# A change to a kernel

A Trainium2 kernel in raw Bass. Each change is traced through the code before it is run; then its result is given, and at the end why.

## The inputs

From the reference program:

~~~python
D_MODEL = 2048
BATCH = 1
SEQ = 256
DEPTH = 2
DEC_BATCH = 1
DEC_SEQ = 64
PAST_LEN = 512
CHUNK = 64
QBLOCK = 128
HEAD_DIM = 64
MIX_WIDTH = D_MODEL
GROUP_WIDTH = MIX_WIDTH // 4
A_HEADS = GROUP_WIDTH // HEAD_DIM
A_KV_HEADS = 2
A_WINDOW = 128
A_WIN_CHUNKS = A_WINDOW // CHUNK
B_HEADS = 4
B_QK_DIM = 64
B_V_DIM = GROUP_WIDTH // B_HEADS
C_HEADS = 8
C_Q_RANK = 384
C_KV_RANK = 128
C_NOPE = 64
C_ROPE = 32
C_V_DIM = GROUP_WIDTH // C_HEADS
ROPE_THETA = 10000.0
D_HEADS = 8
D_HEAD_DIM = GROUP_WIDTH // D_HEADS
D_FF = 4 * D_MODEL
PLE_DIM = 256
NORM_EPS = 1e-6
NEG = -1e30
IN_SPLITS = (A_HEADS * HEAD_DIM, A_KV_HEADS * HEAD_DIM, A_KV_HEADS * HEAD_DIM,
             B_HEADS * 2 * B_QK_DIM, B_HEADS * 2 * B_QK_DIM, B_HEADS * B_V_DIM,
             C_Q_RANK, C_KV_RANK, C_ROPE,
             D_HEADS * D_HEAD_DIM, D_HEADS * D_HEAD_DIM, D_HEADS * D_HEAD_DIM, D_HEADS)
IN_WIDTH = sum(IN_SPLITS)
kernel_name = 'hybrid_stream_encoder_step'
~~~

The reference program's inputs, by name, type and shape:

~~~text
x_prompt: float32 [1, 256, 2048]
x_sample: float32 [1, 64, 2048]
p_prompt: float32 [2, 1, 256, 256]
p_sample: float32 [2, 1, 64, 256]
cache_a_k: float32 [2, 1, 128, 2, 64]
cache_a_v: float32 [2, 1, 128, 2, 64]
cache_b_k: float32 [2, 1, 512, 4, 2, 64]
cache_b_v: float32 [2, 1, 512, 4, 128]
cache_c_kv: float32 [2, 1, 512, 128]
cache_c_krope: float32 [2, 1, 512, 32]
cache_d_k: float32 [2, 1, 512, 8, 64]
cache_d_v: float32 [2, 1, 512, 8, 64]
cache_d_logf: float32 [2, 1, 512, 8]
g_mix: float32 [2, 2048]
w_in: float32 [2, 2048, 4392]
a_gq: float32 [2, 64]
a_gk: float32 [2, 64]
a_sinks: float32 [2, 8]
b_gq: float32 [2, 64]
b_gk: float32 [2, 64]
b_lq1: float32 [2, 64]
b_lk1: float32 [2, 64]
b_lq2: float32 [2, 64]
b_lk2: float32 [2, 64]
b_gout: float32 [2, 128]
c_gcq: float32 [2, 384]
c_wq_up: float32 [2, 384, 768]
c_gckv: float32 [2, 128]
c_wkv_up: float32 [2, 128, 1024]
c_gqn: float32 [2, 64]
c_gkn: float32 [2, 64]
c_gqr: float32 [2, 32]
c_gkr: float32 [2, 32]
d_gq: float32 [2, 64]
d_gk: float32 [2, 64]
d_bf: float32 [2, 8]
w_out: float32 [2, 2048, 2048]
g_mlp: float32 [2, 2048]
w_up: float32 [2, 2048, 8192]
w_down: float32 [2, 8192, 2048]
g_ple: float32 [2, 2048]
w_ple: float32 [2, 256, 2048]
w_ple_gate: float32 [2, 2048, 2048]
~~~

## The kernel

This version passes the check below. Parts that the changes do not touch are left out, as marked.

~~~python
import concourse.bass as bass
from concourse import mybir
from contextlib import ExitStack
DM, SEQ, DSEQ, PAST, DEPTH = 2048, 256, 64, 512, 2
TOK = SEQ + DSEQ
CHUNK, WINDOW = 64, 128
HD = 64
ROPE, CQR, CKVR = 32, 384, 128
FF, PLE = 8192, 256
EPS = 1e-6
NEG = -1e30
KB = DM // 128
UK = 2
XW = 256 + 128
RING = 4
FG = FF // DM
W_A, W_B, W_C, W_D = 0, 768, 2304, 2848
CEXT, DEXT = HD + ROPE, HD + 2
KEYS = PAST + DSEQ
ALLK = KEYS + SEQ
T_ID, T_TRI, T_NDA, T_NDB, T_MC, T_MD, T_NDS, T_COS, T_SIN, T_END = (
# ... lines 22 to 25 left out
VOFF, _n = {}, 0
for _name, _w in VECS:
    VOFF[_name] = _n
    _n += _w
VW = _n
GROUPS = "AABBCCDD"
MAPS = 4
def items_of(group):
    return [((0, 1), 0, 128), ((2, 3), 128, 128)] if group == "B" else [((m,), m * HD, HD) for m in range(MAPS)]
ITEMS = [(j, maps, col, w) for j, g in enumerate(GROUPS) for maps, col, w in items_of(g)]
N_ITEMS = len(ITEMS)
N_MAPS = MAPS * len(GROUPS)
def build(nc, I, O):
# ... lines 39 to 42 left out
    with ctx:
        f32r = mybir.dt.float32r
        top = [nc.sbuf_base + (-nc.sbuf_base) % 64]
        def sb(name, shape, dtype=f32, at=None):
            words = 1
            for n in shape[1:]:
                words *= n
            if at is None:
                at = top[0]
                top[0] += 4 * (words + (-words) % 8)
            return nc.alloc_sbuf_tensor_at(name, shape, dtype, offset=at)
        def sem(name):
            return ctx.enter_context(nc.semaphore(name))
        at = top[0]
        x = sb("x", [128, KB, TOK])
        proj_b = sb("proj_b", [128, 3, 1536], at=at)
        early = top[0]
# ... lines 60 to 62 left out
        xw = sb("xw", [128, KB, XW], f32r, early)
        xv = sb("xv", [128, KB, 256], f32r, early + 4 * KB * XW)
        kext = sb("kext", [128, 7, MAPS, CEXT])
# ... lines 66 to 71 stand in the diff
        at = top[0]
        kT = sb("kT", [128, MAPS, ALLK])
        qT = sb("qT", [128, MAPS, TOK])
        vtok = sb("vtok", [128, 7, 256])
        prob = sb("prob", [128, 4, 960])
        probT = sb("probT", [128, 704])
        xhi = sb("xhi", [128, KB, TOK], f32r, at)
        xlo = sb("xlo", [128, KB, TOK], f32r, at + 4 * KB * TOK)
        assert at + 8 * KB * TOK <= top[0]
# ... lines 81 to 87 stand in the diff
        ones = sb("ones", [128, 128])
        eps = sb("eps", [128, 1])
        at = top[0]
        arena = sb("arena", [128, KB * TOK])
        hlo = sb("hlo", [128, KB, TOK], f32r, at)
        proj_d = arena[:, 0:3 * 1544].rearrange("p (t n) -> p t n", t=3)
        plout = arena[:, :].rearrange("p (b n) -> p b n", b=KB)
        otok = sb("otok", [128, 3, 256])
        otmp = sb("otmp", [128, 3, 256])
        flog = sb("flog", [128, 7, 8])
        fcum = sb("fcum", [128, 7, 8])
        fsm = sb("fsm", [128, 8, 24])
# ... lines 100 to 112 left out
        at = top[0]
        proj_ac = sb("proj_ac", [128, 3, 768], at=at)
# ... lines 115 to 122 left out
        sq = prob[:, :, :].rearrange("p a b -> p (a b)")
        ps = ctx.enter_context(nc.psum_tensor("ps", [128, 8, 512], f32))
        psf = ps[:, :, :].rearrange("p b n -> p (b n)")
        ident = table[:, T_ID:T_ID + 128]
        tri = table[:, T_TRI:T_TRI + 128]
        cos = table[:, T_COS:T_COS + 48].rearrange("p (t n) -> p t n", t=3)
        sin = table[:, T_SIN:T_SIN + 48].rearrange("p (t n) -> p t n", t=3)
        def proj(g):
            return proj_ac if g in "AC" else proj_b if g == "B" else proj_d
        def v(name):
            w = dict(VECS)[name]
            return vec[:, VOFF[name]:VOFF[name] + w]
        raw_loaded = [sem(f"raw_loaded{i}") for i in range(RING)]
        unit_used = sem("unit_used")
# ... lines 137 to 139 left out
        wout_added = sem("wout_added")
# ... lines 141 to 155 left out
        proj_copied = sem("proj_copied")
        sq_ready = sem("sq_ready")
        ssq_ready = sem("ssq_ready")
        root_ready = sem("root_ready")
        group_ready = sem("group_ready")
        prep_full = sem("prep_full")
        prep_copied = [sem("prep_copied_act"), sem("prep_copied_dve")]
        ext_ready = sem("ext_ready")
        lat_full = sem("lat_full")
        lat_copied = [sem("lat_copied_act"), sem("lat_copied_dve")]
        fz_ready = sem("fz_ready")
        fz_act = sem("fz_act")
        flog_ready = sem("flog_ready")
        fcum_full = sem("fcum_full")
# ... lines 170 to 178 left out
        out_ready = sem("out_ready")
        out_copied = sem("out_copied")
        job_out = sem("job_out")
        oT_full = sem("oT_full")
        hid_copied = sem("hid_copied")
        mix_loaded = sem("mix_loaded")
        vec_loaded = sem("vec_loaded")
        kc_loaded = sem("kc_loaded")
        vc_loaded = sem("vc_loaded")
        fc_loaded = sem("fc_loaded")
# ... lines 189 to 205 left out
        UNITS, TAIL0 = 408, 108
# ... lines 207 to 218 left out
        CHUNK_AT = {c[0]: c for cs in WIN.values() for c in cs}
        GROUP_OF = {c[0]: g for g, cs in WIN.items() for c in cs}
        N_WIN = len(CHUNK_AT)
        DONE_A, DONE_B, DONE_D, DONE_C = 2, 5, 9, 11
        FILL = {0: {"prep": 7, "copied": 1, "T0": 9, "T1": 7, "T2": 10, "V2": 1, "T3": 9, "V3": 1, "out": 3},
                1: {"prep": 3, "copied": 1, "T0": 8, "T1": 11, "V1": 1, "T2": 10, "V2": 1, "T3": 9, "V3": 1, "out": 3},
                2: {"prep": 8, "copied": 1, "S0": 3, "T0": 12, "V0": 2, "T1": 10, "out": 8},
                3: {"prep": 10, "copied": 1, "S0": 5, "T0": 12, "T1": 14, "V1": 2, "out": 8}}
# ... lines 227 to 234 stand in the diff
            return [(no, u, t) for no, units, _, _, _ in WIN[g] for u in range(units) for t in range(3)]
        AT, OUT_AT = {}, {}
        STREAM = [(no, u) for no, u, t in pieces("A") if t == 0]
        N_UP = len(STREAM)
        N_WU = sum(c[1] for c in CHUNK_AT.values())
        _todo = pieces("B") + pieces("D") + pieces("C")
        for _j, _places in FILL.items():
# ... lines 242 to 245 left out
        assert not _todo and len(STREAM) == N_WU
        for _round, _jobs in enumerate(((4, 5), (6, 7))):
# ... lines 248 to 255 stand in the diff
                    _n += _w
            assert _n == KB * _parts
        assert len(STREAM) == TAIL0
        POS = {unit: i for i, unit in enumerate(STREAM)}
# ... lines 260 to 265 left out
        USED, _n = {}, N_UP
        for _j in range(len(GROUPS)):
# ... lines 268 to 274 stand in the diff
        KEYS_AT = {j: USED[j - 1, "PREP"] + RING if j else RING for j in range(len(GROUPS))}
# ... lines 276 to 284 left out
        NORM = {n: i for i, n in enumerate(["A", "B", "O2", "O3", "C", "L4", "L5", "D"])}
        N_NORM = len(NORM)
# ... lines 287 to 300 left out
        KEXTENT = {"A": HD, "B": HD, "C": CEXT, "D": DEXT}
# ... lines 302 to 306 left out
            return psf[:, (q % 2) * 1024:(q % 2) * 1024 + 960]
# ... lines 308 to 315 stand in the diff
            return cached_keys(g) + DSEQ
        def kdT(j):
            return kT[0:KEXTENT[GROUPS[j]], :, :]
        def kext_of(g):
            w = KEXTENT[g]
            return kext[:, :, :, :].rearrange("p a b c -> p (a b c)")[:, 0:7 * MAPS * w].rearrange(
                "p (t m c) -> p t m c", t=7, m=MAPS)
        def qext_of(g):
            w = KEXTENT[g]
            return qext[:, :, :, :].rearrange("p a b c -> p (a b c)")[:, 0:3 * MAPS * w].rearrange(
                "p (t m c) -> p t m c", t=3, m=MAPS)
# ... lines 327 to 338 left out
        def cached_key_src(j, m, t):
            g = GROUPS[j]
            return kcache[:, t, m * HD:(m + 1) * HD] if g in "AB" else kext_of(g)[:, t, m, :]
# ... lines 342 to 348 stand in the diff
            if g == "A":
# ... lines 350 to 352 left out
        def _(sp):
            def hold(s, value):
                sp.wait_ge(s, value)
                sp.sem_inc(sp_passed, 1)
            def load(l, q4, u, dst_cols, src, tail=False):
# ... lines 358 to 360 left out
                else:
                    sp.wait_ge(unit_used, l * UNITS + 4 * q4 + u + 1)
# ... lines 363 to 515 left out
            def hold(s, value):
                pool.wait_ge(s, value)
                pool.sem_inc(pool_passed, 1)
# ... lines 519 to 545 left out
        KC = [1, 2, 3, 4, 6, 6, 7, 8]
        VC = [1, 2, 3, 4, 4, 4, 5, 6]
        @block.tensor
        def _(pe):
            mm = nc.tensor.matmul
            def hold(s, value):
                pe.wait_ge(s, value)
                pe.sem_inc(pe_passed, 1)
# ... lines 554 to 618 left out
            def w_out_block(l, r, b, part):
# ... lines 620 to 627 left out
                at = POS[f"out{r}", b // per_unit]
# ... lines 629 to 643 left out
            def prep(l, j):
                g = GROUPS[j] if j != "lat" else None
                for i, (what, m) in enumerate(PREP[j]):
# ... lines 647 to 650 left out
                    if what in ("q", "cq", "kn", "ckvn"):
# ... lines 652 to 659 left out
                        tr(ps[0:w, b, s:s + DSEQ], src(2)[0:DSEQ, :]).then_inc(prep_full, 1)
                    else:
                        for t in range(3 if g == "A" else 0, 4):
# ... lines 663 to 680 stand in the diff
                    else:
                        last.then_inc(unit_used, 3)
# ... lines 683 to 698 stand in the diff
                S, K, km = scores(q), KEXTENT[g], (0 if g == "A" else m)
# ... lines 700 to 731 left out
            def weigh_values(l, it):
                j, maps, col, w = ITEMS[it]
# ... lines 734 to 746 left out
            def attention(l, j):
# ... lines 748 to 756 left out
                for i, it in enumerate(its):
                    following = ITEMS[it + 1][1] if it + 1 in its else ()
                    fill(l, j, f"S{i}")
# ... lines 760 to 765 stand in the diff
                        for m in following:
# ... lines 767 to 786 left out
            for k in range(KB):
# ... lines 788 to 791 left out
                tr(ps[:, k % 8, 256:TOK], arena[0:DSEQ, k * 128:(k + 1) * 128]).then_inc(x_full, 1)
            pe.sem_inc(unit_used, RING)
            with pe.Fori(0, DEPTH) as l:
                hold(half_free, l * CHUNKS + 2)
                for no, u, t in pieces("A"):
                    w_in_piece(l, no, u, t)
                    if (no, u, t) == (0, 7, 2):
                        hold(acc_ready, l * 3 + 1)
                        for tile in range(3):
                            last = mm(ps[:, 3, tile:tile + 1], acc[:, tile * 128:(tile + 1) * 128], ones[:, 0:1],
# ... lines 802 to 831 stand in the diff
                    if g in "AB":
                        hold(kc_loaded, 16 * (l * KC[-1] + KC[j]))
# ... lines 834 to 882 left out
        def norm_views(name):
# ... lines 884 to 889 left out
            if name[0] == "L":
                return [(kext[:, :, :, 0:HD], 7, MAPS, HD, 0), (qext[:, :, :, 0:HD], 3, MAPS, HD, 28),
                        (qext[:, :, :, HD:CEXT], 3, MAPS, ROPE, 40)]
            return [(otok[:, :, :].rearrange("p t (h d) -> p t h d", d=128), 3, 2, 128, 0)]
# ... lines 894 to 900 stand in the diff
            if what == "cq":
                return cqT[:, m * TOK:(m + 1) * TOK], ps[:, b, 0:TOK]
# ... lines 903 to 906 left out
            K = KEXTENT[GROUPS[j]]
# ... lines 908 to 916 left out
        def _(act):
            A = nc.scalar.activation
            def halves(l, units):
                for n in units:
                    s = n % RING
                    _, _, nk, ncol, _ = CHUNK_AT[STREAM[n][0]]
                    act.wait_ge(raw_loaded[s], 16 * (l * SLOT + n // RING + 1))
                    act.wait_ge(unit_used, l * UNITS + n + 1)
                    A(whi[:, s, 0:nk * ncol], ring[:, s, 0:nk * ncol], ACT.Copy).then_inc(hi_ready, 1)
            def gain_pass(l):
                halves(l, (0,))
                act.wait_ge(half_free, l * CHUNKS + 2)
                for b in range(KB):
                    A(xw[:, b, 0:TOK], x[:, b, :], ACT.Copy, scale=gains[:, 0, b:b + 1]).then_inc(gained, 1)
                    if b in (2, 5, 8):
                        halves(l, (b // 3 + 1,))
            def upper_halves(l, n, slots=range(RING)):
                for s in slots:
                    act.wait_ge(raw_loaded[s], 16 * (l * SLOT + n + 1))
                    act.wait_ge(unit_used, l * UNITS + RING * n + s + 1)
                    A(whi[:, s, :], ring[:, s, :], ACT.Copy).then_inc(hi_ready, 1)
# ... lines 938 to 940 left out
                    A(t1[:, b % 2, :], t0[:, b % 2, :], ACT.Sigmoid).then_inc(sig_ready, 1)
# ... lines 942 to 954 stand in the diff
                    spans[w] = (min(lo, o), max(hi, o + t * h))
# ... lines 956 to 961 stand in the diff
                    act.wait_ge(prep_full, l * N_PREP + prep_no(j, i) + 1)
                    dst, src = prep_target(j, what, m, i % 4)
                    A(dst, src, ACT.Copy).then_inc(prep_copied[0], 1)
# ... lines 965 to 979 left out
            def attention(l, j):
                its = [i for i, it in enumerate(ITEMS) if it[0] == j]
                halves(l, HALVES.get((j, "copied"), ()))
                exps(l, j, its[0], ITEMS[its[0]][1])
# ... lines 984 to 989 stand in the diff
                    halves(l, HALVES.get((j, f"T{i}"), ()))
# ... lines 991 to 998 left out
                        exps(l, j, it + 1, following)
# ... lines 1000 to 1005 stand in the diff
                halves(l, HALVES.get((j, "out"), ()))
                if j == len(GROUPS) - 1:
                    upper_halves(l, TAIL0 // RING, (0, 1))
                for fb in range(2):
                    act.wait_ge(oT_full, l * 16 + 2 * j + fb + 1)
                    dst = hhi if GROUPS[j] == "D" else hid
                    A(dst[:, 2 * j + fb, :], ps[:, 4 - fb, 0:TOK], ACT.Copy).then_inc(hid_copied, 1)
            act.wait_ge(cleared, 1)
            with act.Fori(0, DEPTH) as l:
# ... lines 1015 to 1019 left out
                act.wait_ge(proj_copied, l * N_WIN + DONE_A)
                norm(l, "A")
                for j, g in enumerate(GROUPS):
                    if j == 2:
                        act.wait_ge(lam_in, l + 1)
                        A(lam[:, 2:4], lam[:, 0:2], ACT.Exp).then_inc(lam_exp, 1)
                        act.wait_ge(proj_copied, l * N_WIN + DONE_B)
                        norm(l, "B", HALVES[2, "prep"][0:1])
                        halves(l, HALVES[2, "prep"][1:])
                    if j == 4:
# ... lines 1030 to 1055 stand in the diff
                    attention(l, j)
# ... lines 1057 to 1073 left out
        def _(dve):
# ... lines 1075 to 1077 left out
            def done(ins):
                count[0] += 1
                ins.then_inc(step, 1)
                dve.wait_ge(step, here[0] + count[0])
            here = [None]
            def mul(out, a, b):
                return V.tensor_tensor(out, a, b, ALU.mult)
            def add(out, a, b):
                return V.tensor_tensor(out, a, b, ALU.add)
# ... lines 1087 to 1117 left out
            def copy_chunk(l, no):
                _, units, nk, ncol, c0 = CHUNK_AT[no]
# ... lines 1120 to 1124 left out
                for t in range(3):
                    if t < 2:
                        dve.wait_ge(proj_full, l * 2 * N_WIN + 2 * no + t + 1)
                    else:
                        dve.wait_ge(unit_used, l * UNITS + POS[no, units - 1] + 1 + RING)
# ... lines 1130 to 1135 left out
                V.scalar_tensor_tensor(out=dst[0:DSEQ, :], in0=src[DSEQ:128, :], scalar=rtok[0:DSEQ, 2:3], in1=dst[0:DSEQ, :],
                                       op0=ALU.mult, op1=ALU.add).then_inc(proj_copied, 1)
            def filled(l, j, place):
# ... lines 1139 to 1141 left out
                for r, b, part in OUT_AT.get((j, place), []):
# ... lines 1143 to 1146 left out
                    if b % OUT_UNIT[r] < OUT_UNIT[r] - 1:
                        dve.wait_ge(wout_full, l * KB // 2 + b // 2 + 1)
# ... lines 1149 to 1167 stand in the diff
                return proj(g)[:, :, a:b].rearrange("p t (h d) -> p t h d", d=d)
            def rope(x1, x2, c, s, a, b):
                mul(a, x2, s)
                done(mul(b, x1, s))
                mul(x1, x1, c)
# ... lines 1173 to 1178 stand in the diff
                    dve.wait_ge(prep_full, l * N_PREP + prep_no(j, i) + 1)
                    dst, src = prep_target(j, what, m, i % 4)
                    V.tensor_copy(dst, src).then_inc(prep_copied[1], 1)
            def bias_and_max(l, j, maps):
                g, hh = GROUPS[j], j % 2
                for m in maps:
# ... lines 1185 to 1203 left out
                    if g == "A":
                        sink = v("a_sinks")[:, q:q + 1].broadcast_to([128, 3])
                        done(V.tensor_tensor(mx[:, q, :], mx[:, q, :], sink, ALU.max))
                        V.tensor_tensor(es[:, q, :], sink, mx[:, q, :], ALU.subtract).then_inc(sink_ready, 1)
                    V.tensor_scalar(sm[:, q, :], mx[:, q, :], -scale_of(g), None, ALU.mult).then_inc(shift_ready, 1)
            def attention(l, j):
                g, hh = GROUPS[j], j % 2
# ... lines 1211 to 1216 stand in the diff
                    following = ITEMS[it + 1][1] if it + 1 in its else ()
# ... lines 1218 to 1237 left out
                        dve.wait_ge(out_ready, l * N_ITEMS + it)
# ... lines 1239 to 1244 stand in the diff
                    o = ps[:, 4, 0:3 * w].rearrange("p (t d) -> p t d", t=3)
# ... lines 1246 to 1251 left out
                    else:
                        done(last)
                        V.tensor_copy(otmp[:, 0, 0:1], otok[:, 0, 0:1]).then_inc(out_copied, 1)
                    filled(l, j, f"V{i}")
                if g == "B":
                    norm(l, f"O{j}")
                    gain(otok[:, :, :].rearrange("p t (h d) -> p t h d", d=128), v("b_gout"), 3, 2, 128).then_inc(job_out, 1)
                else:
                    V.tensor_copy(otmp[:, 0, 1:2], otok[:, 0, 0:1]).then_inc(job_out, 1)
# ... lines 1261 to 1283 left out
            with dve.Fori(0, DEPTH) as l:
# ... lines 1285 to 1299 left out
                gain(heads("A", 512, 640), v("a_gk"), 3, 2, HD).then_inc(group_ready, 1)
                for j, g in enumerate(GROUPS):
                    if j == 2:
# ... lines 1303 to 1307 left out
                        gain(heads("B", 512, 1024), v("b_gk"), 3, 8, HD).then_inc(group_ready, 1)
                    if j == 4:
# ... lines 1310 to 1314 left out
                        a = otmp[:, 0, 0:48].rearrange("p (t n) -> p t n", t=3)
                        b = otmp[:, 0, 48:96].rearrange("p (t n) -> p t n", t=3)
# ... lines 1317 to 1400 stand in the diff
                    prep(l, j)
# ... lines 1402 to 1405 left out
                dve.wait_ge(stored["D"], 16 * N_STORED["D"] * (l + 1))
# ... lines 1407 to 1417 left out
                with dve.Fori(0, FG) as g:
# ... lines 1419 to 1423 left out
                    for c in range(4):
                        for m in range(4):
                            block_done(l, MLP0 + 64 * g + 8 * c, 4 + 8 * g + c, m)
                            ins = V.scalar_tensor_tensor(out=t0[:, m % 2, :], in0=ps[:, 4 * (c % 2) + m, 0:TOK], scalar=0.0,
# ... lines 1428 to 1508 left out
    for tile, first in enumerate((0, 128, PAST)):
# ... lines 1510 to 1519 left out
    arrays, I, O = {}, {}, {}
# ... lines 1521 to 1523 left out
        I[name] = nc.dram_tensor(f"in_{name}", a.shape, mybir.dt.from_np(a.dtype), kind="ExternalInput").ap()
# ... lines 1525 to 1529 left out
~~~

## The check

Each version is built for the chip and then run in the instruction-level simulator with its race detector on. The run must end, and the outputs must be finite and agree with the reference within bounds. A version can fail by a data race, a semaphore race, a deadlock, NaN or inf, wrong values, a read of memory that it has not written, or a refusal by the build. The simulator fills memory that was never written with NaN and refuses most reads of bytes that still belong to an earlier tile.

## Change 1, to the kernel above

~~~diff
--- before.py
+++ after.py
@@ -66,6 +66,8 @@
         qext = sb("qext", [128, 3, MAPS, CEXT])
         cqT = sb("cqT", [128, 3 * TOK + 64])
         ckvT = sb("ckvT", [128, ALLK])
+        vtok5 = sb("vtok5", [128, 7, 256])
+        assert top[0] <= early + 4 * KB * (XW + 256)
         top[0] = early + 4 * KB * (XW + 256)
         kcache = sb("kcache", [128, 4, 256])
         wlo = sb("wlo", [128, RING, 1024], f32r, top[0] - 4 * RING * 1024)
@@ -81,7 +83,9 @@
         at = top[0]
         ring = sb("ring", [128, RING, 1024])
         rlo = sb("rlo", [128, RING, 1024], f32r, at)
+        at = top[0]
         whi = sb("whi", [128, RING, 1024], f32r)
+        ahead = sb("ahead", [128, 3072], at=at)
         table = sb("table", [128, T_END])
         vec = sb("vec", [128, VW])
         gains = sb("gains", [128, 3, KB])
@@ -227,8 +231,9 @@
         OUT_K = [(0, 8), (8, 12)]
         OUT_PARTS = (2, 1)
         OUT_UNIT = (1, 2)
-        OUT_FILL = {4: {"norm": 4, "lat": 8, "T0": 1, "T1": 1, "T2": 1, "T3": 1},
-                    5: {"lat": 8, "copied": 1, "T0": 2, "T1": 2, "T2": 2, "T3": 1},
+        LAT_AT = {(4, "lat"): 0, (4, "T0"): 1}
+        OUT_FILL = {4: {"norm": 4, "lat": 6, "T0": 2, "T1": 2, "T2": 2, "T3": 2},
+                    5: {"copied": 2, "T0": 3, "T1": 3, "T2": 3, "T3": 3},
                     6: {"norm": 4, "prep": 1, "T0": 1, "T1": 1, "T2": 1, "T3": 1},
                     7: {"prep": 1, "T0": 2, "T1": 2, "T2": 1, "T3": 1}}
         def pieces(g):
@@ -248,8 +253,8 @@
             _n, _parts = 0, OUT_PARTS[_round]
             for _j in _jobs:
                 for _place, _w in OUT_FILL[_j].items():
-                    if _place == "lat":
-                        STREAM += [("lat", 4 * (_j - 4) + i) for i in range(4)]
+                    if (_j, _place) in LAT_AT:
+                        STREAM += [("lat", 4 * LAT_AT[_j, _place] + i) for i in range(4)]
                     OUT_AT[_j, _place] = [(_round, (_n + i) // _parts, (_n + i) % _parts) for i in range(_w)]
                     STREAM += [(f"out{r}", b // OUT_UNIT[r]) for r, b, part in OUT_AT[_j, _place]
                                if part == 0 and b % OUT_UNIT[r] == 0]
@@ -268,7 +273,7 @@
             for _place in ("norm", "lat", "prep", "PREP", "copied", "S0", "T0", "V0", "S1", "T1", "V1",
                            "T2", "V2", "T3", "V3", "PV", "out", "OT"):
                 _n += sum(t == 2 for no, u, t in AT.get((_j, _place), []))
-                _n += 4 * (_place == "lat" and _j in (4, 5))
+                _n += 4 * ((_j, _place) in LAT_AT)
                 _n += sum(part == OUT_PARTS[r] - 1 and b % OUT_UNIT[r] == OUT_UNIT[r] - 1
                           for r, b, part in OUT_AT.get((_j, _place), []))
                 USED[_j, _place] = _n
@@ -308,8 +313,11 @@
         def transposed(it):
             b = 2 * (ITEMS[it][1][-1] % 2)
             return ps[:, b, :], ps[:, b + 1, :]
-        def lat_bank(i):
-            return (3 + i) % 5
+        def lat_bank(hh, i):
+            return 5 + i % 3 if hh else (3 + i) % 5
+        def latent_values(hh):
+            return vtok5 if hh else vtok
+        CUM = ps[:, 4, 448:504]
         def cached_keys(g):
             return WINDOW if g == "A" else PAST
         def samples(g):
@@ -342,7 +350,7 @@
         def values(j, col, w, t):
             g, hh = GROUPS[j], j % 2
             if g == "C":
-                return vtok[:, t, col:col + w]
+                return latent_values(hh)[:, t, col:col + w]
             if t < 4:
                 return vtok[:, t, 0:HD] if g == "A" else vtok[:, t, col:col + w]
             tile = {4: 2, 5: 0, 6: 1}[t]
@@ -663,18 +671,18 @@
                             src = kcache[:, t, 0:CKVR] if what == "ckvc" else cached_key_src(j, m, t)
                             last = tr(ps[0:src.shape[1], b, t * 128:(t + 1) * 128], src)
                         last.then_inc(prep_full, 1)
-            def latents(l, j):
-                hh = j - 4
+            def latents(l, hh):
                 hold(pad_cleared, l + 1)
                 a, d = prep_waits(l, "lat", len(PREP["lat"]))
                 hold(prep_copied[0], a)
                 hold(prep_copied[1], d)
                 if hh:
-                    hold(hid_copied, l * 16 + 2 * j)
+                    hold(wout_added, l * 2 * KB + OUT_AT[4, "T0"][0][1])
+                first = 5 * hh
                 w = [unit(l, POS["lat", 4 * hh + k])[:, 0:MAPS * CEXT] for k in range(3)]
                 for t in range(3):
                     for k in range(3):
-                        last = mm(ps[:, t, 0:MAPS * CEXT], cqT[:, k * TOK + t * 128:k * TOK + t * 128 + 128],
+                        last = mm(ps[:, first + t, 0:MAPS * CEXT], cqT[:, k * TOK + t * 128:k * TOK + t * 128 + 128],
                                   w[k], start=(k == 0), stop=(k == 2))
                     if t < 2:
                         last.then_inc(lat_full, 1)
@@ -683,16 +691,37 @@
                 wk = unit(l, POS["lat", 4 * hh + 3])[:, 0:512]
                 for i in range(7):
                     off = i * 128 if i < 5 else KEYS + (i - 5) * 128
-                    if i in (2, 3, 4):
-                        hold(lat_copied[1], l * 12 + 6 * hh + i - 1)
-                    if i == 5:
-                        hold(lat_copied[0], l * 8 + 4 * hh + 1)
-                    if i == 6:
-                        hold(lat_copied[1], l * 12 + 6 * hh + 4)
-                    last = mm(ps[:, lat_bank(i), :], ckvT[:, off:off + 128], wk, start=True, stop=True)
+                    if hh:
+                        if i < 3:
+                            hold(lat_copied[1], l * 12 + 6 + i + 1)
+                        elif i % 2:
+                            hold(lat_copied[0], l * 8 + 4 + (i - 3) // 2 + 1)
+                        else:
+                            hold(lat_copied[1], l * 12 + 6 + 3 + (i - 4) // 2 + 1)
+                    else:
+                        if i in (2, 3, 4):
+                            hold(lat_copied[1], l * 12 + i - 1)
+                        if i == 5:
+                            hold(lat_copied[0], l * 8 + 1)
+                        if i == 6:
+                            hold(lat_copied[1], l * 12 + 4)
+                    last = mm(ps[:, lat_bank(hh, i), :], ckvT[:, off:off + 128], wk, start=True, stop=True)
                     if i < 6:
                         last.then_inc(lat_full, 1)
                 last.then_inc(unit_used, 1)
+                if hh:
+                    hold(lat_copied[0], l * 8 + 8)
+                    hold(lat_copied[1], l * 12 + 12)
+            def cumulate(l):
+                hold(flog_ready, l + 1)
+                hold(fc_loaded, 16 * (l + 1))
+                for tiles in ([0, 1, 2, 3, 4], [5, 6]):
+                    for n, t in enumerate(tiles):
+                        rows = DSEQ if t == 4 else 128
+                        for e in tiles[:n]:
+                            mm(CUM[:, t * 8:(t + 1) * 8], ones[:, :], flog[:, e, :], start=(e == tiles[0]), stop=False)
+                        last = mm(CUM[:, t * 8:(t + 1) * 8], tri[0:rows, :], flog[0:rows, t, :], start=(n == 0), stop=True)
+                last.then_inc(fcum_full, 1)
             def score_map(l, q):
                 j, m = q // MAPS, q % MAPS
                 g = GROUPS[j]
@@ -760,6 +789,10 @@
                     if g == "B":
                         for m in following[0:1]:
                             score_map(l, j * MAPS + m)
+                    if (j, i) == (4, 0):
+                        latents(l, 1)
+                    if (j, i) == (5, 3):
+                        cumulate(l)
                     fill(l, j, f"T{i}")
                     transpose_probs(l, it)
                     if g != "B":
@@ -802,30 +835,18 @@
                                       start=True, stop=True)
                         last.then_inc(rms_summed, 1)
                 for j, g in enumerate(GROUPS):
-                    if j in (5, 6):
-                        hold(hid_copied, l * 16 + 2 * j)
                     if j == 4:
                         fill(l, j, "norm")
                         hold(hid_copied, l * 16 + 2 * j)
                         hold(group_ready, l * 4 + 3)
                         hold(kc_loaded, 16 * (l * KC[-1] + KC[4]))
                         prep(l, "lat")
-                    if g == "C":
-                        latents(l, j)
+                        latents(l, 0)
                         fill(l, j, "lat")
                     if j == 6:
                         fill(l, j, "norm")
-                        hold(flog_ready, l + 1)
-                        hold(fc_loaded, 16 * (l + 1))
-                        for tiles in ([0, 1, 2, 3, 4], [5, 6]):
-                            for n, t in enumerate(tiles):
-                                rows = DSEQ if t == 4 else 128
-                                for e in tiles[:n]:
-                                    mm(ps[:, 0, t * 8:(t + 1) * 8], ones[:, :], flog[:, e, :], start=(e == tiles[0]), stop=False)
-                                last = mm(ps[:, 0, t * 8:(t + 1) * 8], tri[0:rows, :], flog[0:rows, t, :], start=(n == 0), stop=True)
-                        last.then_inc(fcum_full, 1)
                     fill(l, j, "prep")
-                    if j in (1, 2, 3):
+                    if j in (1, 2, 3, 5, 6):
                         hold(hid_copied, l * 16 + 2 * j)
                     if j == 7:
                         hold(split_ready, l * 36 + 2)
@@ -894,7 +915,7 @@
         def sq_views(name):
             out, at = [], 0
             for _, t, h, w, _ in norm_views(name):
-                out.append(sq[:, at:at + t * h * w].rearrange("p (t h d) -> p t h d", t=t, h=h))
+                out.append((ahead if name in ("L5", "D") else sq)[:, at:at + t * h * w].rearrange("p (t h d) -> p t h d", t=t, h=h))
                 at += t * h * w
             return out
         def prep_target(j, what, m, b):
@@ -942,13 +963,12 @@
             def rms_root(l, n, src, dst):
                 act.wait_ge(rms_summed, l * N_RMS + n + 1)
                 A(dst, src, ACT.Sqrt, bias=eps[:, 0:1], scale=1.0 / DM).then_inc(rms_ready, 1)
-            def norm(l, name, beside=()):
-                n = l * N_NORM + NORM[name] + 1
+            def norm_squares(name):
                 for (src, t, h, w, _), dst in zip(norm_views(name), sq_views(name)):
                     last = A(dst, src, ACT.Square)
                 last.then_inc(sq_ready, 1)
-                halves(l, beside)
-                act.wait_ge(ssq_ready, n)
+            def norm_root(l, name):
+                act.wait_ge(ssq_ready, l * N_NORM + NORM[name] + 1)
                 spans = {}
                 for _, t, h, w, o in norm_views(name):
                     lo, hi = spans.get(w, (o, o))
@@ -956,6 +976,34 @@
                 for w, (lo, hi) in spans.items():
                     last = A(root[:, lo:hi], ssq[:, lo:hi], ACT.Sqrt, bias=eps[:, 0:1], scale=1.0 / w)
                 last.then_inc(root_ready, 1)
+            def norm(l, name, beside=()):
+                norm_squares(name)
+                halves(l, beside)
+                norm_root(l, name)
+            def latent_copies(l, hh):
+                for i in range(0, 7, 2):
+                    if i < 6:
+                        act.wait_ge(lat_full, l * 16 + 8 * hh + 2 + i + 1)
+                    else:
+                        act.wait_ge(unit_used, l * UNITS + POS["lat", 4 * hh + 3] + 1 + RING)
+                    src = ps[:, lat_bank(hh, i), :].rearrange("p (m d) -> p m d", m=MAPS)
+                    A(kext[:, i, :, 0:HD], src[:, :, 0:HD], ACT.Copy)
+                    A(latent_values(hh)[:, i, :].rearrange("p (m d) -> p m d", m=MAPS), src[:, :, HD:128], ACT.Copy)\
+                        .then_inc(lat_copied[0], 1)
+                act.wait_ge(lat_copied[1], l * 12 + 6 * hh + 6)
+                act.wait_ge(lat_copied[0], l * 8 + 4 * hh + 4)
+            def ahead_of(l, j, i):
+                if (j, i) == (4, 0):
+                    norm_root(l, "L5")
+                if (j, i) == (4, 1):
+                    act.wait_ge(fz_ready, 2 * l + 1)
+                    A(fsm[:, 2, :], fsm[:, 1, :], ACT.Exp, scale=-1.0).then_inc(fz_act, 1)
+                if (j, i) == (4, 2):
+                    norm_squares("D")
+                if (j, i) == (5, 0):
+                    act.wait_ge(fz_ready, 2 * l + 2)
+                    A(fsm[:, 5, :], fsm[:, 3, :], ACT.Ln).then_inc(fz_act, 1)
+                    norm_root(l, "D")
             def prep(l, j):
                 for i in range(0, len(PREP[j]), 2):
                     what, m = PREP[j][i]
@@ -984,6 +1032,9 @@
                 nb = cached_keys(GROUPS[j]) // 128
                 for i, it in enumerate(its):
                     following = ITEMS[it + 1][1] if it + 1 in its else ()
+                    if (j, i) == (4, 0):
+                        latent_copies(l, 1)
+                        norm_squares("L5")
                     halves(l, HALVES.get((j, f"S{i}"), ()))
                     if GROUPS[j] == "B":
                         exps(l, j, it + 1, following[0:1])
@@ -1000,6 +1051,7 @@
                     halves(l, HALVES.get((j, f"V{i}"), ()))
                     if GROUPS[j] == "B":
                         exps(l, j, it + 1, following[1:2])
+                    ahead_of(l, j, i)
                 if GROUPS[j] == "B":
                     act.wait_ge(out_copied, l * N_ITEMS + its[-1] + 1)
                     norm(l, f"O{j}")
@@ -1030,26 +1082,8 @@
                         act.wait_ge(proj_copied, l * N_WIN + DONE_C)
                         norm(l, "C")
                         prep(l, "lat")
-                    if g == "C":
-                        hh = j - 4
-                        for i in range(0, 7, 2):
-                            if i < 6:
-                                act.wait_ge(lat_full, l * 16 + 8 * hh + 2 + i + 1)
-                            else:
-                                act.wait_ge(unit_used, l * UNITS + POS["lat", 4 * hh + 3] + 1 + RING)
-                            src = ps[:, lat_bank(i), :].rearrange("p (m d) -> p m d", m=MAPS)
-                            A(kext[:, i, :, 0:HD], src[:, :, 0:HD], ACT.Copy)
-                            A(vtok[:, i, :].rearrange("p (m d) -> p m d", m=MAPS), src[:, :, HD:128], ACT.Copy)\
-                                .then_inc(lat_copied[0], 1)
-                        act.wait_ge(lat_copied[1], l * 12 + 6 * hh + 6)
-                        act.wait_ge(lat_copied[0], l * 8 + 4 * hh + 4)
-                        norm(l, f"L{j}")
-                    if j == 6:
-                        act.wait_ge(fz_ready, 2 * l + 1)
-                        A(fsm[:, 2, :], fsm[:, 1, :], ACT.Exp, scale=-1.0).then_inc(fz_act, 1)
-                        norm(l, "D")
-                        act.wait_ge(fz_ready, 2 * l + 2)
-                        A(fsm[:, 5, :], fsm[:, 3, :], ACT.Ln).then_inc(fz_act, 1)
+                        latent_copies(l, 0)
+                        norm(l, "L4")
                     if j in (0, 1, 3):
                         halves(l, HALVES[j, "prep"])
                     prep(l, j)
@@ -1149,19 +1183,22 @@
                     else:
                         dve.wait_ge(unit_used, l * UNITS + POS[f"out{r}", b // OUT_UNIT[r]] + 1 + RING)
                     add(x[:, b, :], ps[:, out_bank(b), 0:TOK], x[:, b, :]).then_inc(wout_added, 1)
-            def norm(l, name):
-                n = l * N_NORM + NORM[name] + 1
-                dve.wait_ge(sq_ready, n)
+            def norm_sums(l, name):
+                dve.wait_ge(sq_ready, l * N_NORM + NORM[name] + 1)
                 for (_, t, h, w, o), s in zip(norm_views(name), sq_views(name)):
                     last = V.tensor_reduce(ssq[:, o:o + t * h], s, X, ALU.add)
                 last.then_inc(ssq_ready, 1)
+            def norm_scale(l, name):
                 tot = sum(t * h for _, t, h, _, _ in norm_views(name))
-                dve.wait_ge(root_ready, n)
+                dve.wait_ge(root_ready, l * N_NORM + NORM[name] + 1)
                 done(V.reciprocal(rstd[:, 0:tot], root[:, 0:tot]))
                 for view, t, h, w, o in norm_views(name):
                     r = rstd[:, o:o + t * h].rearrange("p (t h) -> p t h", t=t).unsqueeze(3).broadcast_to([128, t, h, w])
                     last = mul(view, view, r)
                 done(last)
+            def norm(l, name):
+                norm_sums(l, name)
+                norm_scale(l, name)
             def gain(view, g, t, h, w):
                 return mul(view, view, g.unsqueeze(1).unsqueeze(1).broadcast_to([128, t, h, w]))
             def heads(g, a, b, d=HD):
@@ -1173,6 +1210,105 @@
                 done(mul(x2, x2, c))
                 V.tensor_tensor(x1, x1, a, ALU.subtract)
                 return add(x2, x2, b)
+            def latent_copies(l, hh):
+                for t in range(3):
+                    if t < 2:
+                        dve.wait_ge(lat_full, l * 16 + 8 * hh + t + 1)
+                    else:
+                        dve.wait_ge(unit_used, l * UNITS + POS["lat", 4 * hh + 2] + 1 + RING)
+                    V.tensor_copy(qext[:, t, :, :], ps[:, 5 * hh + t, 0:MAPS * CEXT].rearrange("p (m d) -> p m d", m=MAPS))\
+                        .then_inc(lat_copied[1], 1)
+                for i in (1, 3, 5):
+                    dve.wait_ge(lat_full, l * 16 + 8 * hh + 2 + i + 1)
+                    src = ps[:, lat_bank(hh, i), :].rearrange("p (m d) -> p m d", m=MAPS)
+                    V.tensor_copy(kext[:, i, :, 0:HD], src[:, :, 0:HD])
+                    V.tensor_copy(latent_values(hh)[:, i, :].rearrange("p (m d) -> p m d", m=MAPS), src[:, :, HD:128])\
+                        .then_inc(lat_copied[1], 1)
+            def latent_gains():
+                gain(kext[:, :, :, 0:HD], v("c_gkn"), 7, MAPS, HD)
+                done(gain(qext[:, :, :, :], vec[:, VOFF["c_gqn"]:VOFF["c_gqn"] + CEXT], 3, MAPS, CEXT))
+            def latent_keys(l, j):
+                a = otmp[:, 0, 0:192].rearrange("p (t m n) -> p t m n", t=3, m=MAPS)
+                b = otmp[:, 1, 0:192].rearrange("p (t m n) -> p t m n", t=3, m=MAPS)
+                c4 = cos.unsqueeze(2).broadcast_to([128, 3, MAPS, 16])
+                s4 = sin.unsqueeze(2).broadcast_to([128, 3, MAPS, 16])
+                rope(qext[:, :, :, HD:HD + 16], qext[:, :, :, HD + 16:CEXT], c4, s4, a, b)
+                dve.wait_ge(kc_loaded, 16 * (l * KC[-1] + KC[4]))
+                V.tensor_copy(kext[:, 0:4, :, HD:CEXT],
+                              kcache[:, 0:4, CKVR:CKVR + ROPE].unsqueeze(2).broadcast_to([128, 4, MAPS, ROPE]))
+                V.tensor_copy(kext[:, 4:5, :, HD:CEXT],
+                              proj_ac[:, 2:3, 512:544].unsqueeze(2).broadcast_to([128, 1, MAPS, ROPE]))
+                V.tensor_copy(kext[:, 5:7, :, HD:CEXT],
+                              proj_ac[:, 0:2, 512:544].unsqueeze(2).broadcast_to([128, 2, MAPS, ROPE]))\
+                    .then_inc(ext_ready, 1)
+            def forget_rows():
+                return [fsm[:, i, :] for i in range(7)]
+            def forget_input(l):
+                z, az, e, u, d, ln, r = forget_rows()
+                dve.wait_ge(proj_copied, l * N_WIN + DONE_D)
+                done(add(z.rearrange("p (t h) -> p t h", t=3), proj_d[:, :, 1536:1544],
+                         v("d_bf").unsqueeze(1).broadcast_to([128, 3, 8])))
+                done(V.tensor_scalar(az, z, -1.0, None, ALU.mult))
+                V.tensor_tensor(az, az, z, ALU.max).then_inc(fz_ready, 1)
+            def forget_log_input(l):
+                z, az, e, u, d, ln, r = forget_rows()
+                dve.wait_ge(fz_act, 2 * l + 1)
+                done(V.tensor_scalar(u, e, 1.0, None, ALU.add))
+                V.tensor_scalar(d, u, 1.0, 1e-30, ALU.subtract, ALU.add).then_inc(fz_ready, 1)
+            def forget_log(l):
+                z, az, e, u, d, ln, r = forget_rows()
+                dve.wait_ge(fz_act, 2 * l + 2)
+                done(V.reciprocal(r, d))
+                done(V.tensor_scalar(ln, ln, 1e-30, None, ALU.add))
+                done(mul(r, r, ln))
+                done(mul(r, r, e))
+                zt, rt = z.rearrange("p (t h) -> p t h", t=3), r.rearrange("p (t h) -> p t h", t=3)
+                for o, i, n in ((5, 0, 2), (4, 2, 1)):
+                    last = V.scalar_tensor_tensor(out=flog[:, o:o + n, :], in0=zt[:, i:i + n, :], scalar=0.0,
+                                                  in1=rt[:, i:i + n, :], op0=ALU.min, op1=ALU.subtract)
+                last.then_inc(flog_ready, 1)
+            def forget_keys(l, j):
+                hh = j % 2
+                K, Q = kext_of("D"), qext_of("D")
+                dve.wait_ge(kc_loaded, 16 * (l * KC[-1] + KC[j]))
+                sel = slice(hh * 4, hh * 4 + 4)
+                V.tensor_copy(K[:, 0:4, :, 0:HD], kcache[:, :, :].rearrange("p t (m d) -> p t m d", m=MAPS))
+                nk = proj_d[:, :, 512 + hh * 256:768 + hh * 256].rearrange("p t (m d) -> p t m d", m=MAPS)
+                nq = proj_d[:, :, hh * 256:(hh + 1) * 256].rearrange("p t (m d) -> p t m d", m=MAPS)
+                V.tensor_copy(K[:, 4:5, :, 0:HD], nk[:, 2:3, :, :])
+                V.tensor_copy(K[:, 5:7, :, 0:HD], nk[:, 0:2, :, :])
+                V.tensor_copy(Q[:, :, :, 0:HD], nq)
+                V.tensor_scalar(K[:, :, :, HD], fcum[:, :, sel], -(HD ** 0.5), None, ALU.mult)
+                V.memset(K[:, :, :, HD + 1], 1.0)
+                V.memset(Q[:, :, :, HD], 1.0)
+                V.tensor_scalar(Q[:, 0:2, :, HD + 1], fcum[:, 5:7, sel], HD ** 0.5, None, ALU.mult)
+                V.tensor_scalar(Q[:, 2:3, :, HD + 1], fcum[:, 4:5, sel], HD ** 0.5, None, ALU.mult)\
+                    .then_inc(ext_ready, 1)
+            def ahead_of(l, j, i):
+                if (j, i) == (4, 0):
+                    norm_sums(l, "L5")
+                if (j, i) == (4, 1):
+                    forget_input(l)
+                    norm_scale(l, "L5")
+                if (j, i) == (4, 2):
+                    latent_gains()
+                if (j, i) == (4, 3):
+                    latent_keys(l, 5)
+                if (j, i) == (5, 0):
+                    forget_log_input(l)
+                    norm_sums(l, "D")
+                if (j, i) == (5, 1):
+                    norm_scale(l, "D")
+                if (j, i) == (5, 2):
+                    forget_log(l)
+                    gain(heads("D", 0, 512), v("d_gq"), 3, 8, HD)
+                if (j, i) == (5, 3):
+                    dve.wait_ge(fcum_full, l + 1)
+                    V.tensor_copy(fcum[:, :, :], CUM.rearrange("p (t h) -> p t h", t=7))
+                    gain(heads("D", 512, 1024), v("d_gk"), 3, 8, HD).then_inc(group_ready, 1)
+                    dve.wait_ge(group_ready, 4 * l + 4)
+                if (j, i) == (6, 3):
+                    forget_keys(l, 7)
             def prep(l, j):
                 for i in range(1, len(PREP[j]), 2):
                     what, m = PREP[j][i]
@@ -1211,6 +1347,8 @@
                 its = [i for i, it in enumerate(ITEMS) if it[0] == j]
                 filled(l, j, "copied")
                 bias_and_max(l, j, ITEMS[its[0]][1])
+                if j == 4:
+                    latent_copies(l, 1)
                 for i, it in enumerate(its):
                     _, maps, col, w = ITEMS[it]
                     q = j * MAPS + maps[0]
@@ -1239,6 +1377,7 @@
                     V.tensor_copy(probT[:, 0:384], transposed(it)[0][:, 0:384]).then_inc(probT_copied[1], 1)
                     filled(l, j, f"T{i}")
                     bias_and_max(l, j, following[1:2] if g == "B" else following)
+                    ahead_of(l, j, i)
                     dve.wait_ge(out_ready, l * N_ITEMS + it + 1)
                     if it == its[0] and j:
                         dve.wait_ge(oT_full, l * 16 + 2 * j)
@@ -1317,84 +1456,14 @@
                         rope(proj_ac[:, :, 512:528], proj_ac[:, :, 528:544], cos, sin, a, b).then_inc(group_ready, 1)
                         prep(l, "lat")
                         filled(l, j, "norm")
-                    if g == "C":
-                        hh = j - 4
-                        for t in range(3):
-                            if t < 2:
-                                dve.wait_ge(lat_full, l * 16 + 8 * hh + t + 1)
-                            else:
-                                dve.wait_ge(unit_used, l * UNITS + POS["lat", 4 * hh + 2] + 1 + RING)
-                            V.tensor_copy(qext[:, t, :, :], ps[:, t, 0:MAPS * CEXT].rearrange("p (m d) -> p m d", m=MAPS))\
-                                .then_inc(lat_copied[1], 1)
-                        for i in (1, 3, 5):
-                            dve.wait_ge(lat_full, l * 16 + 8 * hh + 2 + i + 1)
-                            src = ps[:, lat_bank(i), :].rearrange("p (m d) -> p m d", m=MAPS)
-                            V.tensor_copy(kext[:, i, :, 0:HD], src[:, :, 0:HD])
-                            V.tensor_copy(vtok[:, i, :].rearrange("p (m d) -> p m d", m=MAPS), src[:, :, HD:128])\
-                                .then_inc(lat_copied[1], 1)
-                        norm(l, f"L{j}")
-                        gain(kext[:, :, :, 0:HD], v("c_gkn"), 7, MAPS, HD)
-                        done(gain(qext[:, :, :, :], vec[:, VOFF["c_gqn"]:VOFF["c_gqn"] + CEXT], 3, MAPS, CEXT))
-                        a = otmp[:, 0, 0:192].rearrange("p (t m n) -> p t m n", t=3, m=MAPS)
-                        b = otmp[:, 1, 0:192].rearrange("p (t m n) -> p t m n", t=3, m=MAPS)
-                        c4 = cos.unsqueeze(2).broadcast_to([128, 3, MAPS, 16])
-                        s4 = sin.unsqueeze(2).broadcast_to([128, 3, MAPS, 16])
-                        rope(qext[:, :, :, HD:HD + 16], qext[:, :, :, HD + 16:CEXT], c4, s4, a, b)
-                        dve.wait_ge(kc_loaded, 16 * (l * KC[-1] + KC[4]))
-                        V.tensor_copy(kext[:, 0:4, :, HD:CEXT],
-                                      kcache[:, 0:4, CKVR:CKVR + ROPE].unsqueeze(2).broadcast_to([128, 4, MAPS, ROPE]))
-                        V.tensor_copy(kext[:, 4:5, :, HD:CEXT],
-                                      proj_ac[:, 2:3, 512:544].unsqueeze(2).broadcast_to([128, 1, MAPS, ROPE]))
-                        V.tensor_copy(kext[:, 5:7, :, HD:CEXT],
-                                      proj_ac[:, 0:2, 512:544].unsqueeze(2).broadcast_to([128, 2, MAPS, ROPE]))\
-                            .then_inc(ext_ready, 1)
+                        latent_copies(l, 0)
+                        norm(l, "L4")
+                        latent_gains()
+                        latent_keys(l, 4)
                         filled(l, j, "lat")
                     if j == 6:
-                        z, az, e, u, d, ln, r = (fsm[:, i, :] for i in range(7))
-                        dve.wait_ge(proj_copied, l * N_WIN + DONE_D)
-                        done(add(z.rearrange("p (t h) -> p t h", t=3), proj_d[:, :, 1536:1544],
-                                 v("d_bf").unsqueeze(1).broadcast_to([128, 3, 8])))
-                        done(V.tensor_scalar(az, z, -1.0, None, ALU.mult))
-                        V.tensor_tensor(az, az, z, ALU.max).then_inc(fz_ready, 1)
-                        norm(l, "D")
-                        dve.wait_ge(fz_act, 2 * l + 1)
-                        done(V.tensor_scalar(u, e, 1.0, None, ALU.add))
-                        V.tensor_scalar(d, u, 1.0, 1e-30, ALU.subtract, ALU.add).then_inc(fz_ready, 1)
-                        gain(heads("D", 0, 512), v("d_gq"), 3, 8, HD)
-                        dve.wait_ge(fz_act, 2 * l + 2)
-                        done(V.reciprocal(r, d))
-                        done(V.tensor_scalar(ln, ln, 1e-30, None, ALU.add))
-                        done(mul(r, r, ln))
-                        done(mul(r, r, e))
-                        zt, rt = z.rearrange("p (t h) -> p t h", t=3), r.rearrange("p (t h) -> p t h", t=3)
-                        for o, i, n in ((5, 0, 2), (4, 2, 1)):
-                            last = V.scalar_tensor_tensor(out=flog[:, o:o + n, :], in0=zt[:, i:i + n, :], scalar=0.0,
-                                                          in1=rt[:, i:i + n, :], op0=ALU.min, op1=ALU.subtract)
-                        last.then_inc(flog_ready, 1)
-                        gain(heads("D", 512, 1024), v("d_gk"), 3, 8, HD).then_inc(group_ready, 1)
+                        forget_keys(l, 6)
                         filled(l, j, "norm")
-                        dve.wait_ge(group_ready, 4 * l + 4)
-                        dve.wait_ge(fcum_full, l + 1)
-                        done(V.tensor_copy(fcum[:, :, :], ps[:, 0, 0:56].rearrange("p (t h) -> p t h", t=7)))
-                    if g == "D":
-                        hh = j % 2
-                        K, Q = kext_of("D"), qext_of("D")
-                        dve.wait_ge(kc_loaded, 16 * (l * KC[-1] + KC[j]))
-                        if hh:
-                            dve.wait_ge(job_out, l * 8 + j + 1)
-                        sel = slice(hh * 4, hh * 4 + 4)
-                        V.tensor_copy(K[:, 0:4, :, 0:HD], kcache[:, :, :].rearrange("p t (m d) -> p t m d", m=MAPS))
-                        nk = proj_d[:, :, 512 + hh * 256:768 + hh * 256].rearrange("p t (m d) -> p t m d", m=MAPS)
-                        nq = proj_d[:, :, hh * 256:(hh + 1) * 256].rearrange("p t (m d) -> p t m d", m=MAPS)
-                        V.tensor_copy(K[:, 4:5, :, 0:HD], nk[:, 2:3, :, :])
-                        V.tensor_copy(K[:, 5:7, :, 0:HD], nk[:, 0:2, :, :])
-                        V.tensor_copy(Q[:, :, :, 0:HD], nq)
-                        V.tensor_scalar(K[:, :, :, HD], fcum[:, :, sel], -(HD ** 0.5), None, ALU.mult)
-                        V.memset(K[:, :, :, HD + 1], 1.0)
-                        V.memset(Q[:, :, :, HD], 1.0)
-                        V.tensor_scalar(Q[:, 0:2, :, HD + 1], fcum[:, 5:7, sel], HD ** 0.5, None, ALU.mult)
-                        V.tensor_scalar(Q[:, 2:3, :, HD + 1], fcum[:, 4:5, sel], HD ** 0.5, None, ALU.mult)\
-                            .then_inc(ext_ready, 1)
                     if j == 7:
                         dve.wait_ge(stored["C"], 16 * N_STORED["C"] * (l + 1))
                         split_heads(l, 6)
~~~

### Trace

1. The hunks, in order.
- `vtok5` is added after `ckvT`, with an assert. `ahead` (3072 words) is laid over `whi`.
- `LAT_AT` and `OUT_FILL` move the second latent's units to (4, "T0"). `STREAM` and `USED` follow.
- `lat_bank(hh, i)`, `latent_values(hh)` and `CUM = ps[:, 4, 448:504]` are defined, and `values` uses the second.
- PE: `latents(l, 1)` runs inside attention (4,0) on banks 5 to 7. `cumulate` runs inside (5,3) on bank 4. The old calls go, and the `hid_copied` holds of jobs 5 and 6 move after the "prep" fill.
- ACT: `norm` is split. L5 and D squares go to `ahead`, and `latent_copies` and `ahead_of` are interleaved.
- DVE: the same split. `forget_*`, `latent_keys` and `latent_gains` are interleaved, and the `job_out` wait of job 7 goes.

2. Do the fill counts hold? Round 0 has two parts per block and needs 16*2 = 32. Job 4 gives 4+6+2+2+2+2 = 18 and job 5 gives 2+3+3+3+3 = 14. The total is 32, and `assert _n == KB * _parts` holds. The latent units remain 8, so `TAIL0` stays 108. In `STREAM` the second four come before the T0 out units, and PE calls `latents(l, 1)` before `fill(l, j, "T0")`. The orders agree.

3. Does `ahead` have the room and the time? D needs 3*16*64 = 3072 words. L5 needs 7*4*64 + 3*4*64 + 3*4*32 = 2944. Both fit. `whi` was last used by the C windows, and ACT has passed `act.wait_ge(proj_copied, l * N_WIN + DONE_C)`. The D squares at (4,2) follow `norm_root(l, "L5")`, which waits for `ssq_ready`, so the L5 sums are done. The D sums are done before `upper_halves` in job 7, because `norm_root(l, "D")` waited for them. Closed.

4. Does `vtok5` fit? Words from `early` are 2560 of `hid`, kext 2688, qext 1152, cqT 1024, ckvT 832 and vtok5 1792: 10048 against 10240. It lies on the second and third slots of `wlo`, which starts at word 7168. `vtok5` lives only in jobs 4 and 5; the lines that write `wlo` are left out. All seven tiles get all 128 rows, since each `ckvT[:, off:off + 128]` has 128 columns, ending at 704+128 = 832.

5. Are banks 5 to 7 free for `latents(l, 1)`? `OUT_AT[4, "T0"][0]` is n = 10, so block 5, part 0. The hold asks for `wout_added` at l*32+5, which is blocks 0 to 4 and no open block. Q tiles go to banks 5, 6 and 7.
- i=0 waits for DVE count 12l+7, the copy of q0. i=2 waits for 12l+9.
- i=3 returns to bank 5 and waits for ACT count 8l+5, the copy of i=0.
- i=4 waits for DVE 12l+10, the copy of i=1. i=5 waits for ACT 8l+6, the copy of i=2.
- i=6 waits for DVE 12l+11, the copy of i=3.

The closing holds 8l+8 and 12l+12 free the banks for the T0 fill.

6. Can this form a cycle? DVE does its first `bias_and_max` and then `latent_copies(l, 1)`. ACT does its first `exps` and then the copies. PE holds only `pad_cleared`, latent prep copies and block sums, all earlier in each queue. No cycle is printed. Overwriting `kext` is safe: `lat_full` comes from matmuls behind prep(4)'s transposes, and the Trainium skill (TensorE: Matmul & The Clock Gate) says matmuls complete in program order.

7. Shared norm scratch: `ssq` for D is rewritten at DVE (5,0), after `norm_scale(l, "L5")` waited for `root_ready`. `root` for D is written after ACT waited for D's `ssq_ready`, later still. The forget chain alternates `fz_ready` 2l+1, `fz_act` 2l+1, `fz_ready` 2l+2, `fz_act` 2l+2, each issued before its waiter. `forget_keys(l, 7)` at (6,3) writes `kext` after prep(6) finished, because DVE has passed earlier `out_ready` waits of job 6. It needs the eighth kcache load, whose hold is left out. `fc_loaded` at (5,3) also depends on left-out queue lines.

8. Bank 4 at (5,3) before item 3. DVE's item output is `o = ps[:, 4, 0:3 * w]`, columns 0 to 191. `CUM` is columns 448 to 503 of the same 2 KiB bank, all partitions. Is `cumulate` ordered after DVE's read of item 2's output? PE holds `flog_ready` and `fc_loaded`. `flog_ready` comes from `forget_log(l)` in `ahead_of(l, 5, 2)`, which stands before `dve.wait_ge(out_ready, l * N_ITEMS + it + 1)` for item 2 and before the read of `o`. Neither hold covers that read. After PE's item 2 values, `cumulate` can write bank 4 while DVE reads it. A hold on `out_copied` might stand in the left-out lines, so this instance is possible rather than certain.

9. Bank 4 after `cumulate`. DVE's item 3 order is the `probT` copy with `.then_inc(probT_copied[1], 1)`, then `filled(l, j, "T3")`, then `dve.wait_ge(fcum_full, l + 1)` and `V.tensor_copy(fcum[:, :, :], CUM...)`. PE after `fcum_full` does fill T3, `transpose_probs` and `weigh_values`. The last writes bank 4 for item 3. Its known release from DVE is `probT_copied`, raised before the CUM read. The completion of that read is first signalled through `group_ready` 4l+4. The changed PE code has no hold on it between `cumulate` and item 3's values, and no printed hold covers it. An `out_copied` hold for item 2 would not cover this read either, since that copy is earlier on DVE.

10. Do disjoint columns excuse it? The bytes do not overlap, and `start=True` clears bits only, so finished sums survive. The Trainium skill's PSUM page, however, says that a TensorE write and a VectorE read on one bank and quadrant at once raise PSUM_COLLISION even at disjoint columns, and that guards must go by bank. The old code read the sums from bank 0 with job 6's scores behind `group_ready` and `ext_ready`, both raised after that copy. The move to bank 4 loses that order.

11. Remaining DVE neighbours: the `fcum` copy has no `done`, but the later gain raises `group_ready` and DVE waits for 4l+4, so `forget_keys(l, 6)` reads finished data. `latent_keys` reuses `otmp` on the same queue, with `done` between its products and their use.

12. Weighing: counts, aliases and the latent move close. The unclosed place is bank 4. The first meeting is `cumulate` against DVE's read of item 2's output. The firmer one is DVE's read of `CUM` against PE's item 3 values. Values would otherwise be right, so the forecast is an unordered PSUM bank access. The doubt is whether a left-out hold or a byte-wise detector lets it through.

Verdict before the run: it fails with a data race (chance of passing: 42 in 100).

### Result

The version failed with a data race.

~~~text
PsumBankConflict: PSUM bank conflict (core 0): PE WRITE(ps) and the earlier DVE READ(ps) both use PSUM bank 4, partitions 0-31, and nothing orders them: the earlier instruction is DVE instruction #527 and engine PE is only synchronized with DVE instructions through #525.
Prior Instruction I-13096 : DVE TensorTensor wait:S[out_ready]>=R[DVE_tmp_13049] out=[dt.float32@otok_80_set+128:[[768, 128], [256, 3], [1, 64]]] in=[dt.float32@ps_set+2048:[[4096, 128], [1, 192]], dt.float32@rinv_89_set+66:[[96, 128], [1, 3], [0, 64]]] op=AluOpType.mult  update:S[out_copied]++1
Current Instruction I-5751 :  PE Matmult out=[dt.float32@ps_set+2496:[[4096, 128], [1, 8]]] in=[dt.float32@flog_82_set:[[56, 128], [1, 8]], dt.float32@table_73_set+128:[[1696, 128], [1, 128]]] start_tensor_calc=True stop_tensor_calc=True tile_size=(128, 128) tile_position=(0, 0) 
~~~

## Trying a fix

Step 8 found this: `ps_set+2496` is `CUM` in `cumulate`, and DVE #527 reads item 2's output (`ps_set+2048`, `otok` column 128), beyond PE's known #525. A repair needs `out_copied` before `cumulate`, and `group_ready` before item 3's values for step 9's second meeting.

~~~diff
--- before.py
+++ after.py
@@ -793,7 +793,10 @@
                         latents(l, 1)
                     if (j, i) == (5, 3):
+                        hold(out_copied, l * N_ITEMS + it)
                         cumulate(l)
                     fill(l, j, f"T{i}")
                     transpose_probs(l, it)
+                    if (j, i) == (5, 3):
+                        hold(group_ready, l * 4 + 4)
                     if g != "B":
                         for m in following:
~~~

The first hold counts every item before item 3, so #527 has finished. The second stands behind the fill and transposes DVE needs before reading `CUM`, and before the values, so no printed line closes a cycle. `group_ready` follows the `CUM` copy on DVE. The risk is a later fault not yet reached: the eighth `kcache` load awaited inside job 6, whose hold is left out, or the `vtok5` overlay. A pass is more likely than not. Chance of passing: 68 in 100.

The patched version failed with a data race.

~~~text
RaceCondition: Single-core race (core 0)
WRITE(hid_51) without proper synchronization with prior op READ(hid_51) which is PE instruction #2248, but this WRITE is only synchronized with PE instructions through #2238.
Prior Instruction I-5853 :  PE Matmult out=[dt.float32@ps_set+3072:[[4096, 128], [1, 320]]] in=[dt.float32@hid_51_set+3200:[[5120, 128], [1, 320]], dt.float32@ring_69_set+640:[[4096, 128], [1, 128]]] start_tensor_calc=False stop_tensor_calc=False tile_size=(128, 128) tile_position=(0, 0) 
Current Instruction I-10967 : ACT Activation wait:S[oT_full]>=R[Activation_tmp_10794] out=[dt.float32@hid_51_set+3200:[[5120, 128], [1, 320]]] in=[dt.float32@ps_set+2048:[[4096, 128], [1, 320]], 0, 1, 0] func=ActivationFunctionType.Copy  update:S[hid_copied]++1
~~~

### A second try, on top of the first

The first fault is gone: the run no longer reports bank 4, and a second fault that it hid now shows. `hid_51_set+3200` is block 10 of 320 columns. ACT writes it as `2 * j + fb` with j 5 and fb 0, from bank 4. By `OUT_K`, output blocks of round 1 use head blocks 8 to 11, and job 6's "norm" fill starts that round; the reader, writing bank 6, is likely its second block. The change moved job 6's `hold(hid_copied, l * 16 + 2 * j)` from before that fill to after the "prep" fill. PE therefore read block 10 before ACT had copied it, and PE #2248 lies beyond the #2238 that ACT knows. The repair must restore the count of 12 before "norm". Job 5's fills are round 0, covered by job 4's count of 8.

~~~diff
--- before.py
+++ after.py
@@ -848,7 +848,8 @@
                         fill(l, j, "lat")
                     if j == 6:
+                        hold(hid_copied, l * 16 + 2 * j)
                         fill(l, j, "norm")
                     fill(l, j, "prep")
-                    if j in (1, 2, 3, 5, 6):
+                    if j in (1, 2, 3, 5):
                         hold(hid_copied, l * 16 + 2 * j)
                     if j == 7:
~~~

At job 6 the count of 12 includes both copies of job 5, so blocks 10 and 11 are written before the fill reads them. ACT makes those copies after PE's job 5 transposes, which stand earlier, so no printed cycle arises, and the kernel before the change had the same order. Later code is still untried: the eighth `kcache` load inside job 6, and the second layer's reuse of the overlays. A pass is more likely than not. Chance of passing: 70 in 100.

The patched version passed the check.

The pass confirms that both orders close these faults in the simulator; the patched version was not run on a chip. No run tested the `group_ready` hold alone, so step 9's meeting rests on the printed lines, and the body of `weigh_values` is left out. That the reported read of `hid` belongs to job 6's "norm" fill is inferred, since the body of `w_out_block` is largely left out. That hold also makes item 3's values wait for DVE's `d_gk` gain, because the `CUM` copy raises no count of its own. The change's early sums, early second latent and bank 4 all stay.

## Why change 1 failed

Two engines' accesses to one PSUM bank and quadrant need an order even when their columns differ, as the message and the PSUM page have it. A semaphore does not order what its engine does after raising it: `forget_log` raises `flog_ready` before DVE waits for item 2's `out_ready`. Before the change the sums stood in bank 0, before job 6's scores.

The second rule is that a hold has to stand before the first access it protects. The earlier `hold(hid_copied, l * 16 + 2 * j)` stood ahead of job 6's "norm" fill.

A chip would be harmed when the bank accesses overlap: the page measures PSUM_COLLISION even at disjoint columns, and mostly wrong data in colliding reads.

The trace in hindsight. Step 8 decided the first fault, down to item 2; the result settles its doubt, since no left-out hold covers this read.

The trace missed the second fault: step 1 lists the move of the `hid_copied` holds, but no step checks which fills then run ahead of them. Step 12 is therefore false in "Values would otherwise be right" and in "The unclosed place is bank 4".

Step 6 is false: "PE holds only `pad_cleared`, latent prep copies and block sums". It also holds `lat_copied`.

Step 10 is false: "both raised after that copy". The old `group_ready` was raised before the `fcum` copy; only `ext_ready` came after.

No run reported step 9's second conflict; the patched version orders it. Steps 4 and 7 rest partly on left-out lines.

To carry over. When a PSUM result is moved to another bank or another phase, check its whole bank, in the quadrants it uses, against every access by another engine, and check that the semaphore the later access waits for is raised after the earlier access, not before it in the same queue. When a hold is moved later, check every access that now runs ahead of it.
